# A change to a kernel

A Trainium2 kernel in raw Bass. Each change is traced through the code before it is run; then its result is given, and at the end why.

## The inputs

From the reference program:

~~~python
D_MODEL = 1024
BATCH = 1
SEQ = 512
DEPTH = 2
GRID_W = 64
CTX_LEN = 256
Q_BLOCK = 128
EPS = 1e-6
ROPE_BASE = 10000.0
H_A = 8
Q_LORA = 384
KV_LORA = 256
NOPE_A = 64
ROPE_A = 32
V_A = 64
H_B = 4
DH_B = 64
V_B = 2 * DH_B
D_FF = 2816
CONV_W = 3
QKV_B = H_B * 2 * DH_B
IN_W = Q_LORA + KV_LORA + ROPE_A + 3 * QKV_B + 2 * D_MODEL
N_EVEN = (DEPTH + 1) // 2
N_ODD = DEPTH // 2
POOL_WINDOWS = (2, 4, 8, 16)
POOL_GROUPS = 4
POOL_WIDTH = D_MODEL // 2
POOL_GDIM = POOL_WIDTH // POOL_GROUPS
SGU_GROUPS = 4
SGU_WIDTH = D_MODEL // 2
SGU_GDIM = SGU_WIDTH // SGU_GROUPS
SGU_CHUNK = 128
EVEN_IN = POOL_WIDTH + 2 * SGU_WIDTH
EVEN_MIX = POOL_WIDTH + SGU_WIDTH
NSA_HEADS = 8
NSA_KV_GROUPS = 2
NSA_HPG = NSA_HEADS // NSA_KV_GROUPS
NSA_HEAD_DIM = 64
NSA_WIDTH = NSA_HEADS * NSA_HEAD_DIM
NSA_KV_WIDTH = NSA_KV_GROUPS * NSA_HEAD_DIM
CMP_BLOCK = 32
CMP_STRIDE = 16
CMP_HIDDEN = 128
SEL_BLOCK = 64
SEL_TOPK = 16
WINDOW = 512
FORCE_SCORE = 1.0e4
ROPE_THETA = 500000.0
def setup_inputs(seed=0):
    out = dict(first_inputs(seed))
    for name, value in second_inputs(seed + 1).items():
        if name != "x":
            out[name + "_2"] = value
    return out
def setup_inputs(seed=0):
    import zlib
    import numpy as np
    out = dict(_drawn_inputs(seed))
    spreads = {}
    factors = {'g_mix': 8.0,
     'g_ffn': 3.745,
     'g_q': 8.0,
     'g_kv': 8.0,
     'lam_q1': 7.201,
     'lam_k1': 8.0,
     'lam_q2': 6.692,
     'lam_k2': 7.873,
     'g_sub': 8.0,
     'conv_b': 8.0,
     'ev_sgu_ln_b_2': 6.504,
     'od_cmp_k_pos_2': 8.0}
    for name, (base, spread) in spreads.items():
        noise = np.random.default_rng([zlib.crc32(name.encode()), seed]).standard_normal(out[name].shape)
        drawn = base * np.exp(spread * noise) if base else spread * noise
        out[name] = __import__('jax').numpy.asarray(drawn.astype(out[name].dtype))
    for name, factor in factors.items():
        out[name] = (out[name] * factor).astype(out[name].dtype)
    return out
~~~

## The kernel

This version passes the check below. Parts that the changes do not touch are left out, as marked.

~~~python
import itertools
import math
from contextlib import ExitStack
import numpy as np
from concourse import mybir
P = 128
D = 1024
DC = D // P
N_LAT, N_CTX = 512, 256
N_TOK = N_LAT + N_CTX
CTX, LAT = (0, N_CTX), (N_CTX, N_TOK)
DEPTH = 2
GRID_W = 64
EPS = 1e-6
H_A, NOPE_A, ROPE_A, V_A = 8, 64, 32, 64
Q_LORA, KV_LORA = 384, 256
H_B, DH_B = 4, 64
F = 2816
FC = F // P
# ... lines 20 to 27 left out
T2 = 512
# ... lines 29 to 96 left out
    nk, at, out = ROWS[name] // P, 0, []
# ... lines 98 to 108 left out
    at, out = 0, {}
# ... lines 110 to 114 left out
C2, NV2 = columns(VEC2)
# ... lines 116 to 123 left out
        self.sem, self.name, self.step, self.count, self.at = sem, name, step, 0, {}
# ... lines 125 to 128 left out
        self.at[key] = self.count
# ... lines 130 to 133 left out
    def wait_ge(self, signal, *key):
        if signal.known is None:
            return
        self.wait_count(signal.sem, signal.name, signal.known[key] * signal.step)
# ... lines 138 to 147 left out
    def take(self, queue, *key, place=None):
        i = self.n % len(self.views) if place is None else place
        self.n += place is None
        assert key not in self.where, (self.name, key)
        if self.held[i] is not None and self.given_back is not None:
            name, event = self.given_back[self.held[i]]
            queue.wait_ge(self.signals[name], *event)
        self.held[i] = key
        self.where[key] = i
        return self.views[i]
    def at(self, *key):
        return self.views[self.known[key] if self.known else 0]
    def back(self, key, signal, *event):
        self.given[key] = signal.name, event
        return signal(*event)
# ... lines 163 to 172 left out
        self.arena, self.at, self.end = arena, start, end
# ... lines 174 to 257 left out
    start, at = [], 0
# ... lines 259 to 269 left out
        lo = scored.get(2 * per_head * (n - 1) - 1, -1) + 1 if n > 1 else 0
        hi = scored[2 * per_head * n] - 1
# ... lines 272 to 297 left out
        out.extend((what, y) for at, y in ob.get(what, ()) if at == x)
# ... lines 299 to 329 left out
def build(nc, dram, out, book):
    with ExitStack() as ctx:
# ... lines 332 to 348 left out
        arena = ctx.enter_context(nc.sbuf_tensor("arena", [P, arena_n], F32))
        psum = ctx.enter_context(nc.psum_tensor("psum", [P, 8 * BANK], F32))
# ... lines 351 to 355 left out
        def buffers(name, views):
            b = Buffers(name, views, book, signals)
            rings.append(b)
            return b
        pe, act, dve, pool, sp = (Queue() for _ in range(5))
        banks = buffers("bank", [psum[:, b * BANK:(b + 1) * BANK] for b in range(8)])
# ... lines 362 to 366 left out
        product = signal("product")
        turned = signal("turned")
        copied = signal("copied")
        squared = signal("squared")
        logged = signal("logged")
        rooted = signal("rooted")
        h_hi = signal("h_hi")
# ... lines 374 to 380 left out
        h_lo = signal("h_lo")
        halves_sum = signal("halves_sum")
        w_lo = signal("w_lo")
        scaled = signal("scaled")
        normed = signal("normed")
# ... lines 386 to 392 left out
        modded = signal("modded")
        added = signal("added")
        conv = signal("conv")
        conv_part = signal("conv_part")
# ... lines 397 to 407 left out
        small_in = load("vec2")
# ... lines 409 to 416 left out
        x_back = {(c, s): load(f"x_back_{c}_{s[0]}") for s in (LAT, CTX) for c in (0, 4)}
        o_in = [load(f"o_{i}") for i in range(3)]
        common = Layout(arena, 0, arena_n)
        raw = [common(SLOT) for _ in range(N_SLOTS)]
# ... lines 421 to 427 stand in the diff
        row_all = common(2 * T2)
        rstd_all = common(2 * T2)
        rstd = rstd_all.rearrange("p (a b) -> p a b", a=2)
        vec2 = common(DEPTH, NV2)
        vecx = common(NV2X)
        vec = common(DEPTH, NV1)
        common_end = common.at
        rows = buffers("row", [row_all[:, i * T2:(i + 1) * T2] for i in range(2)])
        lay = Layout(arena, common_end, arena_n)
        X = lay(DC, N_TOK)
# ... lines 438 to 442 left out
        lam_s = lay(DEPTH, 5)
        gsub_s = lay(DEPTH)
# ... lines 445 to 492 left out
        def dve_prepare():
# ... lines 494 to 501 left out
            dve.e.tensor_tensor(ws[:, i, 1, 0:nk * w], raw_view(key), ws[:, i, 0, 0:nk * w].bitcast(F32),
                                ALU.subtract).then_inc(*w_lo(*key))
# ... lines 504 to 526 left out
        def mm3_side(products, gates):
            n = len(gates)
            for k in range(n):
                pe.wait_ge(*gates[k])
                last = []
                for dst, pairs in products:
                    a, b = pairs[k]
                    pe.e.matmul(dst, a[0], b[0], start=k == 0, stop=False)
# ... lines 535 to 543 stand in the diff
                banks.take(pe, site, s, place=6 + which)
# ... lines 545 to 555 stand in the diff
                pool.wait_ge(squared, site, s, c)
                if c > 1:
                    pool.wait_ge(pooled, site, s, c - 1)
                pool.e.tensor_tensor(acc, acc, rows.at(site, s, c)[:, 0:w], ALU.add).then_inc(
                    *rows.back((site, s, c), pooled, site, s, c))
        def pe_square_summed(site, s, n, w, which):
            pe.wait_ge(pooled, site, s, n - 2)
            pe.wait_ge(squared, site, s, n - 1)
            ps = banks.take(pe, site, s, place=6 + which)
            pe.e.matmul(ps[:, 0:w], ones, rstd[:, which, 0:w], start=True, stop=False)
            pe.e.matmul(ps[:, 0:w], ones, rows.at(site, s, n - 1)[:, 0:w], start=False, stop=True).then_inc(
                *rows.back((site, s, n - 1), product, "square", site, s, n - 1))
        def act_log(site, s, n, w, which, width):
            act.wait_ge(product, "square", site, s, n - 1)
            act.e.activation(rstd[:, which, 0:w], banks.at(site, s)[:, 0:w], ACT.Ln, bias=eps_col,
                             scale=1.0 / width).then_inc(*banks.back((site, s), logged, site, s))
        def act_root(site, s, w, which):
            act.wait_ge(logged, site, s)
            act.e.activation(rstd[:, which, 0:w], rstd[:, which, 0:w], ACT.Exp, scale=-0.5).then_inc(*rooted(site, s))
        scratch = Layout(arena, region, arena_n)
        first_w = [scratch(SLOT) for _ in range(8)]
        junk = scratch(D)
# ... lines 578 to 580 left out
        lam_inits = [0.8 - 0.6 * math.exp(-0.3 * l) for l in range(DEPTH)]
# ... lines 582 to 586 left out
        def sp_setup():
            sp.e.dma_start(silu_c, dram["c_pair"].rearrange("(c p) t -> p c t", p=P)).then_inc(*c_in())
            sp.e.dma_start(ident, dram["ident"]).then_inc(*ident_in())
            for b in range(8):
# ... lines 591 to 595 left out
                if b == 5:
                    x_src = dram["x_t"].rearrange("(c p) t -> p c t", p=P)
                    for s in STREAMS:
                        for c in (0, 4):
                            sp.e.dma_start(X[:, c:c + 4, s[0]:s[1]], x_src[:, c:c + 4, s[0]:s[1]]).then_inc(
# ... lines 601 to 605 left out
            sp.e.dma_start(vec2, dram["vec2"].rearrange("l p n -> p l n")).then_inc(*small_in("vec2"))
            sp.e.dma_start(vecx, dram["vec2x"]).then_inc(*small_in("vecx"))
        def pool_setup():
            pool.e.memset(ones, 1.0).then_inc(*filled("ones"))
            pool.e.memset(eps_col, EPS).then_inc(*filled("eps"))
# ... lines 611 to 625 left out
        def act_setup():
# ... lines 627 to 641 left out
            act.e.activation(lam_s[:, :, 2:4], lam_s[:, :, 0:2], ACT.Exp).then_inc(*exped("lam"))
            act_prepare()
        def dve_setup():
# ... lines 645 to 662 left out
            dve.e.tensor_tensor(lam_p, lam_q, lam_k, ALU.mult).then_inc(*modded("lam_p"))
            dve.wait_ge(modded, "lam_p")
            dve.e.tensor_reduce(lam_s[:, :, 0:2], lam_p, AX.X, ALU.add).then_inc(*dotted("lam"))
            dve.wait_ge(exped, "lam")
            for l in range(DEPTH):
                dve.e.scalar_tensor_tensor(
                    out=lam_s[:, l, 4:5], in0=lam_s[:, l, 3:4], scalar=-lam_inits[l], in1=lam_s[:, l, 2:3],
                    op0=ALU.add, op1=ALU.subtract).then_inc(*modded("lam", l))
# ... lines 671 to 679 left out
        def dve_mods(l, groups, streams):
            for g in groups:
                for s in range(streams):
                    v = mods[l][:, g * DC:(g + 1) * DC, s]
                    a = C1["b_ada"][0] + g * DC
                    dve.e.tensor_tensor(v, v, vec[:, l, a:a + DC], ALU.add).then_inc(*modded("bias", l, g, s))
# ... lines 686 to 712 left out
        def act_modulate(l, which, shift_group):
            for i, s in enumerate(STREAMS if which == 0 else mine(l)):
                for c in range(DC):
                    hi, _ = h_part(c, *s)
                    act.wait_ge(scaled, l, which, s, c)
                    act.e.activation(hi, mod_y[which].at(l, s, c)[:, 0:s[1] - s[0]], ACT.Identity,
                                     bias=mod(l, shift_group, c, i)).then_inc(*h_hi(l, which, s, c))
# ... lines 720 to 780 left out
        def act_latents(l):
# ... lines 782 to 806 left out
            act.e.activation(KRF[kr, CTX[0]:CTX[1]], banks.at("kr", l, CTX)[kr, 0:N_CTX], ACT.Copy,
                             scale=kc("scale_a")[kr, :]).then_inc(*banks.back(("kr", l, CTX), copied, "kr", l, CTX))
# ... lines 809 to 1033 left out
        def act_heads(l):
# ... lines 1035 to 1037 left out
            for item in head_items(l, "act"):
# ... lines 1039 to 1069 left out
                elif what == "b_qk":
                    n, h, g, s = at
                    dst = (q_half, k_half)[g](n, 0)[:, s[0]:s[1]]
                    scale = DH_B ** -0.5 if g == 0 and s == CTX else 1.0
# ... lines 1074 to 1076 left out
                elif what == "b_rope":
                    n, h, g = at
                    act.wait_ge(roped, l, "qk"[g], n)
                    act.e.activation((q_half, k_half)[g](n, 0)[:, LAT[0]:LAT[1]], QT, ACT.Copy,
                                     scale=1.0 if g else DH_B ** -0.5).then_inc(*w_half("qk"[g], l, n, LAT))
                elif what == "scores":
# ... lines 1083 to 1088 left out
                    for sub in range(1 if p["kind"] == "A" else 2):
# ... lines 1090 to 1093 left out
                        row = P2[:, t % 2, :] if sub else score_rows(t)
# ... lines 1095 to 1135 left out
                elif what == "ob_root":
                    n, = at
                    for s in mine(l):
                        act.wait_ge(product, "ob", l, n, s)
                        act.e.activation(SQ_B[:, n % 2, s[0]:s[1]], banks.at("ob", l, n, s)[:, 0:s[1] - s[0]], ACT.Ln,
                                         bias=eps_col, scale=1.0 / P).then_inc(*banks.back(("ob", l, n, s), logged, "ob", l, n, s))
# ... lines 1142 to 1144 left out
        def dve_heads(l):
# ... lines 1146 to 1151 left out
            def weigh(t):
                p, _ = tile_of(pairs, t)
                st = stats[:, t % n_stat, :]
                row, row2 = score_rows(t)[:, 0:p["keys"]], P2[:, t % 2, 0:p["keys"]]
# ... lines 1156 to 1164 left out
            for item in head_items(l, "dve"):
# ... lines 1166 to 1207 left out
                elif what == "b_qk":
# ... lines 1209 to 1217 left out
                    else:
                        scale = 1.0 if g else DH_B ** -0.5
# ... lines 1220 to 1425 left out
        def pool_merge(l):
            for j in range(4):
                pool.wait_ge(gate_out[j], l, len(early_gates(mine(l))) - 4 + j)
            for i, (m, s) in enumerate(merge_steps(l)):
                n = s[1] - s[0]
                pool.wait_ge(scaled, "branch", l, m, s, 1)
                pool.e.tensor_tensor(MG[:, m, s[0]:s[1]], PG[:, 2 * (i % 2), 0:n], PG[:, 2 * (i % 2) + 1, 0:n], ALU.add
                                     ).then_inc(*added("merge", l, m, s))
        def act_split(site, s, src, ready):
            for k in range(DC):
                hi, _ = h_part(k, *s)
                act.wait_ge(*ready(k))
                act.e.activation(hi, src(k), ACT.Copy).then_inc(*h_hi(site, s, k))
        def dve_split(site, s, src, part=h_part):
            for k in range(0, DC, 2):
                hi, lo = part(k, *s)
                dve.wait_ge(h_hi, site, s, k)
                dve.e.tensor_tensor(lo, src(k), hi.bitcast(F32), ALU.subtract).then_inc(*h_lo(site, s, k))
        def pool_split(site, s, src, part=h_part):
            for k in range(1, DC, 2):
                hi, lo = part(k, *s)
                pool.wait_ge(h_hi, site, s, k)
                pool.e.tensor_tensor(lo, src(k), hi.bitcast(F32), ALU.subtract).then_inc(*pool_lo(site, s, k))
        def split_gates(site, s):
            return [((h_lo, pool_lo)[k % 2], site, s, k) for k in range(DC)]
        def pe_out(l):
            for pair in range(DC // 2):
                w = pe_block("w_out", l, pair)
                for j in range(2):
                    m = 2 * pair + j
                    for s in mine(l):
                        ps = banks.take(pe, "out", l, m, s, place=turn6.next())
                        mm3(ps[:, 0:s[1] - s[0]], [(w(k, j * P, (j + 1) * P), h_part(k, *s)) for k in range(DC)],
                            [(h_lo, ("merged", l), s, k) for k in range(DC)]).then_inc(*product("out", l, m, s))
# ... lines 1460 to 1465 left out
        def act_out(l):
            steps = merge_steps(l)
            for m, s in steps:
# ... lines 1469 to 1472 left out
                act.wait_ge(conv, "out", l, m, s)
# ... lines 1474 to 1478 left out
        def dve_out(l):
            errand("load_x", l)
            for m, s in merge_steps(l):
# ... lines 1482 to 1487 left out
                dve.e.scalar_tensor_tensor(out=x, in0=banks.at("out", l, m, s)[:, 0:s[1] - s[0]], scalar=mod(l, 2, m, i),
                                           in1=x, op0=ALU.mult, op1=ALU.add).then_inc(
# ... lines 1490 to 1502 left out
        def pe_ffn(l):
            for half in range(2):
# ... lines 1505 to 1521 left out
                for m in range(DC):
                    w = pe_block("w_down", 2 * l + half, m)
                    for s in mine(l):
                        ps = banks.take(pe, "down", l, half, m, s, place=turn6.next())
                        mm3(ps[:, 0:s[1] - s[0]], [(w(k, 0, P), hid_part(k, *s)) for k in range(HALF_FC)],
                            [(multiplied_lo, l, half, k, s) for k in range(HALF_FC)]).then_inc(
                            *product("down", l, half, m, s))
# ... lines 1529 to 1534 stand in the diff
                n = s[1] - s[0]
                if s == LAT:
                    act_prepare()
                for g in range(2):
# ... lines 1539 to 1542 left out
                    else:
                        act.wait_ge(h_lo, l, 1, mine(l)[-1], DC - 1)
                    act.wait_ge(product, "up", l, half, m, s, g)
                    act.e.activation(y, banks.at("up", l, half, m, s, g)[:, 0:n], ACT.Identity, bias=vc(l, "conv_b", ch),
                                     scale=vc(l, "conv_w", 2 * FC + ch)).then_inc(*copied("up", l, half, m, s, g))
                ya = Y2[0][:, i % 2, 0:n]
                act.wait_ge(conv, "up", l, half, m, s, 0)
                act.e.activation(ya, ya, ACT.Silu).then_inc(*activated("up", l, half, m, s))
                hi, _ = hid_part(m, *s)
                if half == 1:
                    act.wait_ge(product, "down", l, 0, DC - 1, s)
                act.wait_ge(added, "up", l, half, m, s)
# ... lines 1555 to 1558 left out
            for m in range(DC):
                act_prepare()
                for j, s in enumerate(mine(l)):
                    act.wait_ge(conv, "down", l, 1, m, s)
# ... lines 1563 to 1568 stand in the diff
            for i, (half, m, s) in enumerate(up_steps(l)):
                n = s[1] - s[0]
                if s == LAT:
                    dve_prepare()
                for g in range(2):
# ... lines 1574 to 1576 left out
                    dve.e.scalar_tensor_tensor(out=y[:, 1:n], in0=ps[:, 0:n - 1], scalar=vc(l, "conv_w", ch), in1=y[:, 1:n],
                                               op0=ALU.mult, op1=ALU.add).then_inc(*conv_part("up", l, half, m, s, g))
                    dve.wait_ge(conv_part, "up", l, half, m, s, g)
                    dve.e.scalar_tensor_tensor(out=y[:, 0:n - 1], in0=ps[:, 1:n], scalar=vc(l, "conv_w", 4 * FC + ch),
                                               in1=y[:, 0:n - 1], op0=ALU.mult, op1=ALU.add).then_inc(
                        *banks.back(("up", l, half, m, s, g), conv, "up", l, half, m, s, g))
                hi, lo = hid_part(m, *s)
                dve.wait_ge(hid_hi, l, half, m, s)
                dve.e.tensor_tensor(lo, Y2[0][:, i % 2, 0:n], hi.bitcast(F32), ALU.subtract).then_inc(
# ... lines 1586 to 1588 left out
                if (m, s) == (HALF_FC - 1, mine(l)[-1]):
                    if half == 0:
                        dve.wait_ge(dotted, l, 23, 1, len(mine(l)) - 1)
                        dve_mods(l, [5], len(mine(l)))
                        dve.wait_ge(modded, "bias", l, 5, len(mine(l)) - 1)
                    dve_down(l, half)
        def dve_down(l, half):
            for m in range(DC):
                dve_prepare()
                for i, s in enumerate(mine(l)):
                    x = X[:, m, s[0]:s[1]]
                    dve.wait_ge(product, "down", l, half, m, s)
                    dve.e.scalar_tensor_tensor(out=x, in0=banks.at("down", l, half, m, s)[:, 0:s[1] - s[0]],
                                               scalar=mod(l, 5, m, i), in1=x, op0=ALU.mult, op1=ALU.add).then_inc(
                        *banks.back(("down", l, half, m, s), conv, "down", l, half, m, s))
        def pool_ffn(l):
            for i, (half, m, s) in enumerate(up_steps(l)):
                n = s[1] - s[0]
                ya, yb = (Y2[g][:, i % 2, 0:n] for g in range(2))
                pool.wait_ge(activated, "up", l, half, m, s)
                pool.wait_ge(conv, "up", l, half, m, s, 1)
# ... lines 1610 to 1615 stand in the diff
            for i, s in enumerate(mine(l)):
                act_root((site, l), s, s[1] - s[0], i)
        X1 = X
        X2 = Layout(arena, arena_n - DC * T2, arena_n)(DC, T2)
# ... lines 1620 to 1624 left out
        work2 = (lay2.at, mixer_end)
        MX = Layout(arena, common_end, common_end + DC * T2)(DC, T2)
        HIDS2 = hid[:, 0:2 * HALF_FC * T2].rearrange("p (s c t) -> p s c t", s=2, c=HALF_FC)
        pre_rows = Layout(arena, common_end + DC * T2, work1[1])
# ... lines 1629 to 1634 stand in the diff
        con2_in, sgu_in, pos_in, w2_in, dec_in = (load(n) for n in ("const2", "sgu", "positions", "cmp_w2", "decay"))
        cmp_in = [load(f"cmp_w1_{i}") for i in range(2)]
        HS2 = hs[:, 0:2 * DC * T2].rearrange("p (s c t) -> p s c t", s=2, c=DC)
        hs_rest = hs_words[:, 2 * DC * T2:2 * DC * N_TOK]
        def h2_part(k, a, b):
            return HS2[:, 0, k, a:b], HS2[:, 1, k, a:b]
        def hid2_part(k, a, b):
            return HIDS2[:, 0, k, a:b], HIDS2[:, 1, k, a:b]
        def v2(l, name, j=0):
            return vec2[:, l, C2[name][0] + j:C2[name][0] + j + 1]
        def vx(name, j=0, n=1):
            return vecx[:, C2X[name][0] + j:C2X[name][0] + j + n]
        def k2(name):
# ... lines 1648 to 1653 stand in the diff
                dve.e.scalar_tensor_tensor(out=X2[:, c, :], in0=X1[:, c, LAT[0]:LAT[1]], scalar=vx("g_final", c),
                                           in1=rstd[:, 0, :], op0=ALU.mult, op1=ALU.mult).then_inc(*normed("final", c))
        def pe_x_squares(site):
            for c in range(DC):
                pe_square(site, ALL, c, DC, T2, 0)
        def act_x_squares(site, ready):
            for c in range(DC):
                act.wait_ge(*ready(c))
                act_square(site, ALL, c, X2[:, c, :])
# ... lines 1663 to 1683 stand in the diff
            dve.wait_ge(rooted, site, ALL)
            for c in range(DC):
                dve.e.scalar_tensor_tensor(out=MX[:, c, :], in0=MX[:, c, :], scalar=v2(l, gname, c), in1=rstd[:, 0, :],
                                           op0=ALU.mult, op1=ALU.mult).then_inc(*normed(site, c))
        def pool_post_norm(site):
            for c in range(DC):
                pool.wait_ge(normed, site, c)
                pool.e.tensor_tensor(X2[:, c, :], X2[:, c, :], MX[:, c, :], ALU.add).then_inc(*added(site, c))
        def pe_project(key, w, col, x, nk, gates):
            ps = banks.take(pe, *key, place=turn6.next())
            mm3(ps, [(w(k, col, col + P), x(k, *ALL)) for k in range(nk)], gates).then_inc(*product(*key))
        def pe_side(keys, w, gates):
            dst_of = [banks.take(pe, *key, place=turn6.next()) for key in keys]
            last = mm3_side([(ps, [(w(k, j * P, (j + 1) * P), h2_part(k, *ALL)) for k in range(DC)])
# ... lines 1698 to 1700 left out
        def pe_tokens_side(key, w, width, gates):
            dst_of = [banks.take(pe, *key, tt, place=turn6.next()) for tt in range(TT)]
            last = mm3_side([(ps[:, 0:width], [(h2_part(k, tt * P, (tt + 1) * P), w(k, 0, width)) for k in range(DC)])
# ... lines 1704 to 1706 left out
        def pe_tokens(key, w, width, gates):
            for tt in range(TT):
                ps = banks.take(pe, *key, tt, place=turn6.next())
                mm3(ps[:, 0:width], [(h2_part(k, tt * P, (tt + 1) * P), w(k, 0, width)) for k in range(DC)], gates
                    ).then_inc(*product(*key, tt))
        def act_evict(key, dst, func=ACT.Copy, cols=slice(0, T2), **more):
            act.wait_ge(product, *key)
            act.e.activation(dst, banks.at(*key)[:, cols], func, **more).then_inc(*banks.back(key, copied, *key))
        def pe_out_linear(name, site):
            for pair in range(DC // 2):
                w = pe_block(name, 0, pair)
                gates = [(h_lo, site, ALL, k) for k in range(DC)] if site == "ev_y" else split_gates(site, ALL)
                if pair == 0:
                    pe_side([(name, j) for j in range(2)], w, gates)
                for j in range(2 if pair else 0):
                    pe_project((name, 2 * pair + j), w, j * P, h2_part, DC, gates)
                pe_ends((name, 0, pair), name, 2 * pair + 1)
            pe_square_summed(site, ALL, DC, T2, 0)
        def act_out_linear(name, site):
            for m in range(DC):
# ... lines 1727 to 1730 left out
                act_square_summed(site, ALL, m, DC, T2, 0, MX[:, m, :])
            act_log(site, ALL, DC, T2, 0, D)
            act_root(site, ALL, T2, 0)
        def pool_summed(site):
            for m in range(DC):
                pool_square_summed(site, ALL, m, DC, T2, 0)
        ev1, ev2 = Layout(arena, *work1), Layout(arena, *work2)
        EY = ev2(DC, T2)
        EA, EU, EV = ev1(GC, T2), ev1(GC, T2), ev1(TT, T2)
        gb, bs, wst, pw = ev2(2, T2), ev2(GC, P), ev2(GC, P), ev2(GC, P)
# ... lines 1741 to 1747 stand in the diff
            sp.e.dma_start(wst, dram["sgu_wt"].rearrange("g s t -> s g t")).then_inc(*sgu_in("wt"))
            sp.e.dma_start(pw, dram["pool_w"].rearrange("g a b -> a g b")).then_inc(*sgu_in("pool_w"))
        def pe_even(site):
            for b in range(6):
# ... lines 1752 to 1757 left out
                else:
                    for j in range(2):
                        pe_project(("ev", 2 * b - 4 + j), w, j * P, h2_part, DC, pre_gates(site))
                    pe_ends(("ev_w_in", 0, b), "ev", 2 * b - 3)
        def pe_mixed():
            pe.wait_ge(sgu_in, "pool_w")
            pe.wait_ge(filled, "causal")
            for g in range(GC):
                ps = banks.take(pe, "mixed", g, place=turn6.next())
                for tt in range(TT):
                    pe.wait_ge(added, "ev_ln", tt)
# ... lines 1769 to 1775 left out
        def pool_diff(g):
            steps = POOL_WINDOWS[g].bit_length() - 1
            return ES[steps % 2 + 2 * (g % 2)]
# ... lines 1779 to 1784 stand in the diff
                    if b == 1:
                        act.wait_ge(filled, "ev_eps")
                        for tt in range(TT):
                            act.wait_ge(stat, "ev", tt)
                            act.e.activation(mv[:, tt, 1:2], mv[:, tt, 1:2], ACT.Sqrt, bias=ev_eps[:, 0:1]).then_inc(
                                *activated("ev_sqrt", tt))
                    continue
                if b == 5:
                    for g in range(GC):
                        act_evict(("pool", g), EY[:, g, :], ACT.Copy, scale=vx("pool_scale", g))
# ... lines 1795 to 1799 left out
            for k in range(DC):
                act.wait_ge(*((copied, "pool", k) if k < GC else (added, "mixed", k - GC)))
                act.e.activation(h2_part(k, *ALL)[0], EY[:, k, :], ACT.Copy).then_inc(*h_hi("ev_y", ALL, k))
        def dve_even(site):
# ... lines 1804 to 1811 left out
            for tt in range(TT):
# ... lines 1813 to 1816 left out
                dve.e.tensor_scalar(v, v, mv[:, tt, 0:1], mv[:, tt, 1:2], ALU.subtract, ALU.mult).then_inc(
                    *normed("ev", tt))
            dve.wait_ge(con2_in)
            for g, win in enumerate(POOL_WINDOWS):
# ... lines 1821 to 1824 left out
                while k < win:
# ... lines 1826 to 1828 left out
                    dve.e.tensor_tensor(dst[:, k:T2], src[:, k:T2], src[:, 0:T2 - k], ALU.add).then_inc(
                        *conv_part("pool", g, k))
                    dve.e.tensor_copy(dst[:, 0:k], src[:, 0:k]).then_inc(*conv("pool", g, k))
                    dve.wait_ge(conv, "pool", g, k)
# ... lines 1833 to 1836 left out
                dve.wait_ge(conv, "pool_count", g)
                dve.e.scalar_tensor_tensor(out=pool_diff(g), in0=src, scalar=1.0 / win, in1=EA[:, g, :], op0=ALU.mult,
                                           op1=ALU.subtract).then_inc(*weighed("pool", g))
            dve_prepare()
            dve.wait_ge(sgu_in, "pool_w")
            for g in range(GC):
# ... lines 1843 to 1846 left out
                ins.then_inc(*banks.back(("mixed", g), scaled, "mixed", g))
            dve_prepare()
            for k in range(DC):
                hi, lo = h2_part(k, *ALL)
                dve.wait_ge(h_hi, "ev_y", ALL, k)
                dve.e.tensor_tensor(lo, EY[:, k, :], hi.bitcast(F32), ALU.subtract).then_inc(*h_lo("ev_y", ALL, k))
        def pool_even(site):
            pool.wait_ge(normed, "final", 7)
# ... lines 1855 to 1858 left out
            for tt in range(TT):
                v = EV[:, tt, :]
                pool.wait_ge(normed, "ev", tt)
                pool.e.tensor_tensor(v, v, gb[:, 0, :], ALU.mult).then_inc(*multiplied("ev_ln", tt))
                pool.wait_ge(multiplied, "ev_ln", tt)
                pool.e.tensor_tensor(v, v, gb[:, 1, :], ALU.add).then_inc(*added("ev_ln", tt))
            for g in range(GC):
                pool.wait_ge(scaled, "mixed", g)
                pool.wait_ge(copied, "ev", GC + g)
                pool.e.tensor_tensor(EY[:, 4 + g, :], EY[:, 4 + g, :], EU[:, g, :], ALU.mult).then_inc(*added("mixed", g))
# ... lines 1869 to 1885 left out
        def act_glu(l):
            rot = list(rotary_steps()) if l == 0 else []
            for i, (half, m) in enumerate(glu_steps()):
# ... lines 1889 to 1893 left out
                act.wait_ge(scaled, "glu", l, half, m)
                if half == 1:
                    act.wait_ge(product, "glu_down", l, 0, DC - 1)
                act.e.activation(hid2_part(m, *ALL)[0], g, ACT.Copy).then_inc(*hid_hi("glu", l, half, m))
# ... lines 1898 to 1903 left out
            for c in range(DC):
                act_prepare()
                act.wait_ge(conv, "glu_down", l, c)
# ... lines 1907 to 2025 left out
        RET_IN = [(f"rq{c}", 6 + c // 2, c % 2 * P, RQ[c]) for c in range(4)]
# ... lines 2027 to 2366 left out
        def act_nsa():
            for what, *at in nsa_order("act"):
# ... lines 2369 to 2374 left out
                elif what == "fill_out":
                    name, _, _, view = RET_IN[at[0]]
# ... lines 2377 to 2379 left out
                elif what == "scores":
# ... lines 2381 to 2386 left out
                    for br in range(2):
                        act.e.activation(nsa_row(i, br), banks.at("nsa_s", i, br)[:, 0:nsa_row(i, br).shape[-1]], ACT.Exp,
                                         bias=st[:, br:br + 1], accum_out=st[:, 2 + br:3 + br]).then_inc(
# ... lines 2390 to 2589 left out
        def dve_retention():
            dve.wait_ge(dec_in)
            for what, h in RET_ORDER:
# ... lines 2593 to 2603 left out
                elif what == "mean":
                    dve.wait_ge(product, "ret_mean", h)
                    dve.e.scalar_tensor_tensor(out=RO[x], in0=banks.at("ret_mean", h), scalar=-1.0 / P, in1=RO[x],
                                               op0=ALU.mult, op1=ALU.add).then_inc(
                        *banks.back(("ret_mean", h), conv, "ret", h))
                elif what == "var":
                    r = rstd[:, x, :]
                    dve.wait_ge(rooted, "ret", h)
                    dve.e.scalar_tensor_tensor(out=r, in0=RO[x], scalar=vx("gn_g", h), in1=r, op0=ALU.mult, op1=ALU.mult
                                               ).then_inc(*scaled("ret", h))
# ... lines 2614 to 2621 left out
        def sp_errand(what, *rest):
# ... lines 2623 to 2632 left out
            elif what == "store_o":
# ... lines 2634 to 2636 left out
                sp.wait_ge(scaled, "o", l, i)
                sp.e.dma_start(o_store[p["h"] // 2, half_rows(p["h"]), q], OS_A[0:V_A, i % 2, :]).then_inc(
                    *o_out[i % 2](l, i))
            elif what == "store_ob":
                l, n = rest
                sp.wait_ge(normed, "ob", l, n)
# ... lines 2643 to 2650 left out
            elif what == "load_gate":
# ... lines 2652 to 2656 left out
                if i > 1:
                    sp.wait_ge(added, "merge", l, *merge_steps(l)[i - 2])
# ... lines 2659 to 2671 left out
            elif what == "ada":
# ... lines 2673 to 2679 left out
                sp.e.dma_start(ADA[i], flat("w_ada", l, b)[:, j * D:(j + 1) * D]).then_inc(*ada_in[i](l, b, j))
# ... lines 2681 to 2689 left out
            elif what == "store_x":
                sp.wait_ge(conv, "down", 0, 1, DC - 1, CTX)
                sp.e.dma_start(x_store.rearrange("p (c t) -> p c t", c=DC), X[:, :, LAT[0]:LAT[1]]).then_inc(*x_out())
            elif what == "load_x":
                l, = rest
                for s in mine(l):
                    sp.wait_ge(h_lo, ("merged", l), s, DC - 1)
                for s in mine(l):
                    for c in (0, 4):
                        src = dram["x_t"].rearrange("(c p) t -> p c t", p=P)[:, c:c + 4, s[0]:s[1]] if l == 0 else \
                            x_store.rearrange("p (c t) -> p c t", c=DC)[:, c:c + 4, :]
                        sp.e.dma_start(X[:, c:c + 4, s[0]:s[1]], src).then_inc(*x_back[c, s](l))
# ... lines 2702 to 2706 left out
            elif what == "odd":
                sp.wait_ge(h_lo, "mix_1", DC - 1)
# ... lines 2709 to 2716 left out
        def row_free(l, b):
# ... lines 2718 to 2720 left out
            return "square", ("x1", l), mine(l)[-1], DC - 1
        stored = load("out")
        wide_store = nc.dram_tensor("wide_store", (P, 2 * D), F32).ap()
        x_store = nc.dram_tensor("x_store", (P, DC * N_LAT), F32).ap()
        def site_of(l):
            return ("x0", 0) if l == 0 else ("x2", 0)
        def vector_program():
            dve_setup()
            for l in range(DEPTH):
# ... lines 2730 to 2736 left out
                dve_merge(l)
                dve_out(l)
                dve_modulate(l, 1, 3, ("x1", l))
# ... lines 2740 to 2749 stand in the diff
                dve_pre_norm(f"ffn_{l}", l, "ffn_pre")
                dve_glu(l)
                dve_post_norm(("ffn", l), l, "ffn_post")
        def tensor_program():
            pe_setup()
            for l in range(DEPTH):
                pe_latents(l)
                pe_heads(l)
                pe_merge(l)
# ... lines 2759 to 2765 stand in the diff
                pe_glu(l, f"ffn_{l}")
        def scalar_program():
            act_setup()
            act_roots("x0", 0)
            for l in range(DEPTH):
                act_modulate(l, 0, 0)
                act_latents(l)
                act_heads(l)
                act_merge(l)
# ... lines 2775 to 2783 stand in the diff
                act_x_squares(f"ffn_{l}", lambda c: (added, ("ev_y", "od_y")[l], c))
                act_pre_norm(f"ffn_{l}")
                act_glu(l)
        def pool_program():
            pool_setup()
            for l in range(DEPTH):
# ... lines 2790 to 2792 left out
            for l in range(DEPTH):
                (pool_even, pool_odd)[l](f"mix_{l}")
                pool_summed(("ev_y", "od_y")[l])
                pool_post_norm(("ev_y", "od_y")[l])
                pool_summed(("ffn", l))
                pool_post_norm(("ffn", l))
        def sync_program():
# ... lines 2800 to 2802 left out
            sp.wait_ge(added, ("ffn", DEPTH - 1), DC - 1)
            sp.e.dma_start(out.rearrange("(c p) t -> p c t", p=P), X2).then_inc(*stored())
# ... lines 2805 to 2830 left out
def const_arrays():
# ... lines 2832 to 2858 left out
    scale = f32((NOPE_A + ROPE_A) ** -0.5)
# ... lines 2860 to 2913 left out
def lay_out(i):
# ... lines 2915 to 2940 left out
    vx = {"pool_scale": f["ev_pool_scale_2"][0], "gn_g": f["od_ret_gn_g_2"][0], "g_final": f["g_final"],
# ... lines 2942 to 2968 left out
~~~

## The check

Each version is built for the chip and then run in the instruction-level simulator with its race detector on. The run must end, and the outputs must be finite and agree with the reference within bounds. A version can fail by a data race, a semaphore race, a deadlock, NaN or inf, wrong values, a read of memory that it has not written, or a refusal by the build. The simulator fills memory that was never written with NaN and refuses most reads of bytes that still belong to an earlier tile.

## Change 1, to the kernel above

~~~diff
--- before.py
+++ after.py
@@ -421,7 +421,7 @@
         ident, ones = common(P), common(P)
         stats = common(n_stat, 6)
         silu_c = common(DC, 2)
-        eps_col = common(1)
+        eps_col, both_gain, both_eps = common(1), common(DC), common(1)
         wide_at = common.at
         wide = common(2, D)
         common_rows = common.at
@@ -535,9 +535,9 @@
                     pe.e.matmul(dst, a[0], b[1], start=False, stop=False)
                     last.append(pe.e.matmul(dst, a[1], b[0], start=False, stop=k == n - 1))
             return last
-        def act_square(site, s, c, view):
+        def act_square(site, s, c, view, **more):
             row = rows.take(act, site, s, c)[:, 0:view.shape[-1]]
-            act.e.activation(row, view, ACT.Square).then_inc(*squared(site, s, c))
+            act.e.activation(row, view, ACT.Square, **more).then_inc(*squared(site, s, c))
         def pe_square(site, s, c, n, w, which):
             pe.wait_ge(squared, site, s, c)
             if c == 0:
@@ -545,11 +545,11 @@
             ps = banks.views[6 + which]
             pe.e.matmul(ps[:, 0:w], ones, rows.at(site, s, c)[:, 0:w], start=c == 0, stop=c == n - 1).then_inc(
                 *rows.back((site, s, c), product, "square", site, s, c))
-        def act_square_summed(site, s, c, n, w, which, view):
+        def act_square_summed(site, s, c, n, w, which, view, **more):
             if c == 0:
-                act.e.activation(rstd[:, which, 0:w], view, ACT.Square).then_inc(*squared(site, s, c))
+                act.e.activation(rstd[:, which, 0:w], view, ACT.Square, **more).then_inc(*squared(site, s, c))
             else:
-                act_square(site, s, c, view)
+                act_square(site, s, c, view, **more)
         def pool_square_summed(site, s, c, n, w, which):
             if 0 < c < n - 1:
                 acc = rstd[:, which, 0:w]
@@ -1529,6 +1529,8 @@
                     pe_ends(("w_down", 2 * l + half, m), "down", l, half, m, mine(l)[-1])
             for i, s in enumerate(mine(l)):
                 pe_square_summed(("x2", l), s, DC, s[1] - s[0], i)
+                if l == DEPTH - 1:
+                    pe_square_summed("final", s, DC, s[1] - s[0], 1)
         def act_ffn(l):
             steps = up_steps(l)
             for i, (half, m, s) in enumerate(steps):
@@ -1563,6 +1565,8 @@
                     act.wait_ge(dotted, *last_dot(l, "ffn"))
                     act.wait_ge(h_lo, l, 1, mine(l)[-1], DC - 1)
                     act_square_summed(("x2", l), s, m, DC, s[1] - s[0], j, X[:, m, s[0]:s[1]])
+                    if l == DEPTH - 1:
+                        act_square_summed("final", s, m, DC, s[1] - s[0], 1, X[:, m, s[0]:s[1]], scale=vx("g_final", m))
         def dve_ffn(l):
             part = dict(halves=ada_halves(l, "ffn"), loads=[], done=[])
             ada_load(ADA_FFN, part)
@@ -1610,6 +1614,8 @@
                 pool.e.tensor_tensor(ya, ya, yb, ALU.mult).then_inc(*added("up", l, half, m, s))
             for m, s in merge_steps(l):
                 pool_square_summed(("x2", l), s, m, DC, s[1] - s[0], mine(l).index(s))
+                if l == DEPTH - 1:
+                    pool_square_summed("final", s, m, DC, s[1] - s[0], 1)
         def act_roots(site, l):
             for i, s in enumerate(mine(l)):
                 act_log((site, l), s, DC, s[1] - s[0], i, D)
@@ -1629,6 +1635,7 @@
         pre_y = buffers("pre", [pre_rows(T2) for _ in range(2)])
         GLU = Layout(arena, hid_at + 2 * HALF_FC * T2, mixer_end)(2, T2)
         rot_lay = Layout(arena, hid_at + 2 * HALF_FC * T2 + 2 * T2, mixer_end)
+        first_y = buffers("first_pre", [GLU[:, i, :] for i in range(2)])
         posf = rot_lay(T2)
         rot_tmp = [rot_lay(T2) for _ in range(3)]
         cosn, sinn, cosr, sinr = (wide[:, s, a:a + T2] for s in range(2) for a in (0, T2))
@@ -1648,6 +1655,28 @@
             a, b = K2[name]
             return con2[:, a:b]
         ALL = (0, T2)
+        def dve_both():
+            dve.wait_ge(product, "square", ("x2", 1), LAT, DC - 1)
+            dve.e.tensor_scalar(GLU[:, 1, :], banks.at(("x2", 1), LAT), EPS, D * EPS * EPS, ALU.mult, ALU.add).then_inc(
+                *conv_part("both"))
+            dve.wait_ge(product, "square", "final", LAT, DC - 1)
+            dve.wait_ge(conv_part, "both")
+            dve.e.tensor_tensor(rstd[:, 1, :], GLU[:, 1, :], banks.at("final", LAT), ALU.add).then_inc(
+                *banks.back(("final", LAT), conv, "both"))
+            dve.e.tensor_tensor(both_gain, vx("g_final", 0, DC), vec2[:, 0, C2["mix_pre"][0]:C2["mix_pre"][0] + DC],
+                                ALU.mult).then_inc(*modded("both"))
+            dve.wait_ge(modded, "both")
+        def act_both():
+            act.wait_ge(conv, "both")
+            act.e.activation(rstd[:, 1, :], rstd[:, 1, :], ACT.Ln, scale=1.0 / D).then_inc(*logged("both"))
+            act.wait_ge(logged, "both")
+            act.e.activation(rstd[:, 1, :], rstd[:, 1, :], ACT.Exp, scale=-0.5).then_inc(*rooted("mix_0", ALL))
+        def act_last(l):
+            act.wait_ge(product, "square", ("x2", l), LAT, DC - 1)
+            act.e.activation(rstd[:, 0, :], banks.at(("x2", l), LAT), ACT.Ln, bias=eps_col, scale=1.0 / D).then_inc(
+                *banks.back((("x2", l), LAT), logged, ("x2", l), LAT))
+            act_both()
+            act_root(("x2", l), LAT, T2, 0)
         def dve_final(l):
             dve.wait_ge(rooted, ("x2", l), LAT)
             for c in range(DC):
@@ -1663,21 +1692,26 @@
             act_log(site, ALL, DC, T2, 0, D)
             act_root(site, ALL, T2, 0)
         def dve_pre_norm(site, l, gname):
+            y_of = first_y if site == "mix_0" else pre_y
             dve.wait_ge(rooted, site, ALL)
             for c in range(DC + 1):
                 if c < DC:
-                    y = pre_y.take(dve, site, c)
-                    dve.e.scalar_tensor_tensor(out=y, in0=X2[:, c, :], scalar=v2(l, gname, c), in1=rstd[:, 0, :],
-                                               op0=ALU.mult, op1=ALU.mult).then_inc(*scaled(site, c))
+                    y = y_of.take(dve, site, c)
+                    x, gain_c, r = X2[:, c, :], v2(l, gname, c), rstd[:, 0, :]
+                    if site == "mix_0":
+                        x, gain_c, r = X1[:, c, LAT[0]:LAT[1]], both_gain[:, c:c + 1], rstd[:, 1, :]
+                    dve.e.scalar_tensor_tensor(out=y, in0=x, scalar=gain_c, in1=r, op0=ALU.mult, op1=ALU.mult).then_inc(
+                        *scaled(site, c))
                 if c:
                     hi, lo = h2_part(c - 1, *ALL)
                     dve.wait_ge(h_hi, site, c - 1)
-                    dve.e.tensor_tensor(lo, pre_y.at(site, c - 1), hi.bitcast(F32), ALU.subtract).then_inc(
-                        *pre_y.back((site, c - 1), h_lo, site, c - 1))
+                    dve.e.tensor_tensor(lo, y_of.at(site, c - 1), hi.bitcast(F32), ALU.subtract).then_inc(
+                        *y_of.back((site, c - 1), h_lo, site, c - 1))
         def act_pre_norm(site):
+            y_of = first_y if site == "mix_0" else pre_y
             for c in range(DC):
                 act.wait_ge(scaled, site, c)
-                act.e.activation(h2_part(c, *ALL)[0], pre_y.at(site, c), ACT.Copy).then_inc(*h_hi(site, c))
+                act.e.activation(h2_part(c, *ALL)[0], y_of.at(site, c), ACT.Copy).then_inc(*h_hi(site, c))
         def pre_gates(site):
             return [(h_lo, site, c) for c in range(DC)]
         def dve_post_norm(site, l, gname):
@@ -1741,7 +1775,7 @@
         ES = [ev2(T2) for _ in range(4)]
         bn, mv, ev_eps = ev2(TT, 6), ev2(TT, 2), ev2(1)
         def sp_even():
-            sp.wait_ge(normed, "final", 7)
+            sp.wait_ge(conv, "down", 1, 1, DC - 1, LAT)
             sp.e.dma_start(con2, dram["const2"]).then_inc(*con2_in())
             sp.e.dma_start(gb, dram["sgu_gb"]).then_inc(*sgu_in("gb"))
             sp.e.dma_start(bs, dram["sgu_bs"]).then_inc(*sgu_in("bs"))
@@ -1779,6 +1813,7 @@
         def act_even(site):
             for b in range(6):
                 act_prepare()
+                act.wait_ge(normed, "final", DC - 1)
                 if b < 2:
                     for tt in range(TT):
                         act_evict(("ev_v", b, tt), EV[:, tt, 256 * b:256 * (b + 1)], ACT.Gelu_apprx_tanh, slice(0, 256))
@@ -2740,10 +2775,12 @@
                 dve_ffn(l)
                 if l == 0:
                     errand("store_x")
-            dve_final(1)
             errand("even")
+            dve_both()
             for l in range(DEPTH):
                 dve_pre_norm(f"mix_{l}", l, "mix_pre")
+                if l == 0:
+                    dve_final(1)
                 (dve_even, dve_odd)[l](f"mix_{l}")
                 dve_out_linear()
                 dve_post_norm(("ev_y", "od_y")[l], l, "mix_post")
@@ -2759,7 +2796,8 @@
                 pe_out(l)
                 pe_ffn(l)
             for l in range(DEPTH):
-                pe_x_squares(f"mix_{l}")
+                if l:
+                    pe_x_squares(f"mix_{l}")
                 (pe_even, pe_odd)[l](f"mix_{l}")
                 pe_out_linear(("ev_w_out", "od_w_out")[l], ("ev_y", "od_y")[l])
                 pe_x_squares(f"ffn_{l}")
@@ -2775,9 +2813,12 @@
                 act_out(l)
                 act_modulate(l, 1, 3)
                 act_ffn(l)
-                act_roots("x2", l)
+                if l < DEPTH - 1:
+                    act_roots("x2", l)
+            act_last(1)
             for l in range(DEPTH):
-                act_x_squares(f"mix_{l}", lambda c: (added, ("ffn", 0), c) if l else (normed, "final", c))
+                if l:
+                    act_x_squares(f"mix_{l}", lambda c: (added, ("ffn", 0), c))
                 act_pre_norm(f"mix_{l}")
                 (act_even, act_odd)[l](f"mix_{l}")
                 act_out_linear(("ev_w_out", "od_w_out")[l], ("ev_y", "od_y")[l])
~~~

### Trace

1. Hunks in order.
- `eps_col, both_gain, both_eps`: 1 + 8 + 1 words per partition in the common area, 36 bytes more than before.
- `act_square` and `act_square_summed` take `**more`, passed to the activation.
- `pe_ffn`, `act_ffn`, `pool_ffn`: at l = 1 a second sum of squares, key "final", `rstd[:, 1]`, bank 7, two row slots shared.
- `first_y`: two 512-word buffers on `GLU`.
- `dve_both`, `act_both`, `act_last`: new; banks 6 and 7, `GLU[:, 1]`, `rstd` 0 and 1, signals conv_part, conv, modded, logged, rooted.
- `dve_pre_norm`, `act_pre_norm`: `first_y`, X1, `both_gain` and `rstd[:, 1]` for mix_0.
- `sp_even`: the wait moves from normed "final" 7 to conv "down" 1, 1, 7, LAT.
- `act_even`: new wait on normed "final" 7.
- Programs: `dve_final(1)` follows the mix_0 pre-norm; mix_0's `x_squares` goes from PE and ACT; `act_last(1)` replaces `act_roots("x2", 1)`.

2. Is the formula right? With S1 the sum of x² and S2 the sum of (g_final·x)², the two reciprocal roots multiply to 1/sqrt((S1/D + eps)(r1²·S2/D + eps)). Since r1² = 1/(S1/D + eps), this is 1/sqrt(S2/D + eps·S1/D + eps²). The code forms `EPS`·S1 + `D * EPS * EPS`, adds S2, and takes Ln with `scale=1.0 / D` and Exp with -0.5. The Trainium skill's ScalarE page gives func(scale·in + bias), so Square with `scale=vx("g_final", m)` yields (g·x)². `both_gain` multiplies g_final by layer 0's mix_pre, eight columns each. The values agree.

3. Row slots at l = 1, where the new functions treat LAT as the only stream. m = 0: both squares go straight to `rstd[:, 0]` and `rstd[:, 1]`, no row. m = 1: "x2" takes slot 0, "final" slot 1. m = 2: slot 0 again, after `given_back` names pooled for ("x2", 1), c = 1; slot 1 likewise for "final". m = 7: slots 0 and 1, read by PE rather than Pool. Pool runs "x2" then "final" at each m, in ACT's order, and waits pooled c-1 before its in-place add. PE closes with `pe_square_summed` on place 6, then place 7, each waiting pooled 6 and squared 7. No cycle appears.

4. Can the m = 0 write of `rstd[:, 1]` meet an older reader? `act.wait_ge(dotted, *last_dot(l, "ffn"))` and `act.wait_ge(h_lo, l, 1, mine(l)[-1], DC - 1)` stand before it, which puts the layer's last ada dot and its second modulation behind. Older layer-0 use is further back. The later write by `dve_both` waits for product "square" "final" 7, after PE has read that accumulator and Pool has finished. This place is ordered.

5. Operands: `dve.e.tensor_scalar` has one PSUM input; `tensor_tensor` has `GLU[:, 1]` in SBUF and bank 7 in PSUM, one PSUM tensor, which the PSUM page permits. `conv_part("both")` is waited for before `GLU[:, 1]` is read, and modded "both" before `both_gain`. `both_eps` is never read. The wait lines for `vecx` are left out; ACT's first read is late in layer 1, and `dve_final` already read it without a local wait.

6. Who reads bank 6 after PE's last square matmul? In `dve_both`: `dve.wait_ge(product, "square", ("x2", 1), LAT, DC - 1)`, then `tensor_scalar(GLU[:, 1, :], banks.at(("x2", 1), LAT), ...)`. In `act_last`: `act.wait_ge(product, "square", ("x2", l), LAT, DC - 1)`, then Ln from `banks.at(("x2", l), LAT)`. Both engines wait for the same product event and then read all 512 columns of the same bank on all 128 partitions. Does either wait for the other? `act.wait_ge(conv, "both")` comes in `act_both`, which is called after the Ln. DVE waits for no `logged` event anywhere in `dve_both`. Nothing orders the two reads.

7. Do they meet in time? The PE product is the last thing either needs. ACT has just finished the m = 7 squares that PE waited for, and `act_last` follows `act_ffn` with no other wait. DVE has finished the last down add, which preceded those squares, and only the errand call lies between. Both are parked on the product semaphore when it rises. Each read covers 512 elements, about half a microsecond, so overlap is close to certain. The Trainium skill's PSUM page says a ScalarE read with a VectorE read on one bank and quadrant raises a collision, on every measured execute, and returns wrong data; read against read is included. This is an unordered same-bank pair. In the old code only ACT read this bank through `act_log`, so the pair is new.

8. Does bank 6 return too early as well? It is given back on `logged` alone, without DVE's read. The next holder of place 6 is "ev_y", whose matmuls depend on h_lo mix_0, hence on rooted mix_0, hence on conv "both", which DVE issues after its read. The reuse is ordered.

9. X1 stays live longer. `act_even` could overwrite X1 through `ev1`; `act.wait_ge(normed, "final", DC - 1)` precedes every evict in each of the six blocks. `pool_even` keeps its own wait. `MX` is written only later by ACT. `pre_y` lies at common_end + 4096, inside X1's 6144 words, and mix_0 uses `first_y` instead. X1 closes.

10. `sp_even` now may run while `dve_both` and mix_0 use `GLU`. It loads `gb`, `bs`, `wst` and `pw` in `work2`, which ends at mixer_end as GLU's layout does. The lines that set `lay2` and `hid_at` are left out, so whether these bytes meet cannot be settled; it counts only as a residual risk. The down matmuls' reads of hid are behind the new wait.

11. Order at mix_0: ACT posts rooted mix_0 and then rooted "x2". DVE runs the pre-norm first and `dve_final` after, so the counts rise in the waited order. `dve_final` comes before `dve_even`, and ACT's new wait needs only it. `dve_pre_norm` at c reuses a `first_y` slot after h_lo of c - 2, on its own queue. No deadlock.

12. Forecast: arithmetic, row slots and X1's lifetime hold. The fault met first should be the unordered ACT and DVE reads of PSUM bank 6 after the "x2" square, a bank conflict on practically every schedule. The doubt is whether the check flags two reads; the unseen GLU overlap would also be a data race.

Verdict before the run: it fails with a data race (chance of passing: 40 in 100).

### Result

The version failed with a data race.

~~~text
PsumBankConflict: PSUM bank conflict (core 0): Activation READ(psum) and the earlier DVE READ(psum) both use PSUM bank 6, partitions 0-31, and nothing orders them: the earlier instruction is DVE instruction #1947 and engine Activation is only synchronized with DVE instructions through #1946.
Prior Instruction I-3742 : DVE TensorScalarPtr wait:S[product]>=887 out=[dt.float32@arena_set+29632:[[36800, 128], [1, 512]]] in=[dt.float32@psum_set+3072:[[4096, 128], [1, 512]], 0.000001, 0.000000001024] op0=AluOpType.mult reverse0=False op1=AluOpType.add reverse1=False apply_transpose=False is_tensor_scalar_addr=False is_scalar_tensor_tensor=False is_tensor_tensor_scan=False negate_second_output=False  update:S[conv_part]++1
Current Instruction I-27435 : ACT Activation wait:S[product]>=887 out=[dt.float32@arena_set+7486:[[36800, 128], [1, 512]]] in=[dt.float32@psum_set+3072:[[4096, 128], [1, 512]], dt.float32@arena_set+4404:[[36800, 128], [1, 1]], 0.0009765625, 0] func=ActivationFunctionType.Ln  update:S[logged]++1
~~~

## Trying a fix

Step 6 found this fault: DVE #1947, the `tensor_scalar` in `dve_both`, and the Ln in `act_last` both wait only for product 887 before reading bank 6. ACT is synchronized through #1946. It must also wait for #1947's `conv_part("both")`, which comes before any wait on ACT.

~~~diff
--- before.py
+++ after.py
@@ -1674,4 +1674,5 @@
         def act_last(l):
             act.wait_ge(product, "square", ("x2", l), LAT, DC - 1)
+            act.wait_ge(conv_part, "both")
             act.e.activation(rstd[:, 0, :], banks.at(("x2", l), LAT), ACT.Ln, bias=eps_col, scale=1.0 / D).then_inc(
                 *banks.back((("x2", l), LAT), logged, ("x2", l), LAT))
~~~

The Ln now starts after DVE's read of bank 6, and `logged`, which returns the bank, follows both reads. DVE reaches `conv_part("both")` without needing ACT's Ln, so no cycle arises. Bank 7 has one reader. No bytes are added. The remaining risk is the earlier loads of `sp_even`, whose addresses against `GLU` rest on left-out lines; an overlap could show as a second race. Chance of passing: 69 in 100.

The patched version passed the check.

The run confirms that the added wait orders the two reads, and that neither a deadlock nor a second race showed under the check; the patched version was not run on a chip. The patch cures the fault and keeps the whole change. It gives up only the overlap of ACT's Ln with DVE's read of the same bank, which the rule forbids. The risk named for `sp_even` rested on left-out lines and did not show.

## Why change 1 failed

Two engines may not access one PSUM bank and quadrant with nothing to order them, and two reads count. The rule comes from the message, and the PSUM skill page agrees. Before the change only ACT's Ln, through `act_roots`, read this square bank, so no order between readers was needed.

A chip would be harmed if the reads overlap, which the shared release makes likely (not run): the page measured ScalarE-read against VectorE-read colliding on 20 of 20 executes, with wrong data.

The trace in hindsight. The forecast was right, and step 6 decided it. Step 3's absolute slots ("takes slot 0") rest on the number of earlier `rows.take` calls, partly in left-out lines; only the alternation is shown. Step 9's overlap of `ev1` with X1 also rests on left-out layout lines, and its clause on `MX` names only ACT as writer, although `dve_post_norm` also writes `MX`, later still. The result settles step 12's doubt: the check does flag two reads. Step 8's argument on the bank's reuse holds; in the patched version `logged` itself also follows DVE's read. Step 10's open doubt about `gb`, `bs`, `wst` and `pw` against `GLU` concerns lines that the patched version keeps, and its pass settles that doubt for the simulator's check.

To carry over. When a change gives one bank and quadrant of PSUM a second reader on another engine, check that one of the two reads is ordered after the other's completion, by a direct wait or through a chain of waits, because two reads released by the same producer event are still a ScalarE–VectorE bank conflict.
